# A change to a kernel

A Trainium2 kernel in raw Bass. Each change is traced through the code before it is run; then its result is given, and at the end why.

## The inputs

From the reference program:

~~~python
D_MODEL = 1024
BATCH = 1
SEQ = 1024
DEPTH = 1
D_MIX = D_MODEL
ROPE_THETA = 500000.0
Q_BLOCK = 128
NSA_HEADS = 8
NSA_KV_GROUPS = 2
NSA_HPG = NSA_HEADS // NSA_KV_GROUPS
NSA_HEAD_DIM = 64
NSA_ROPE_DIM = NSA_HEAD_DIM // 4
CMP_BLOCK = 32
CMP_STRIDE = 16
CMP_HIDDEN = 4 * NSA_HEAD_DIM
SLC_BLOCK = 64
SLC_TOPK = 16
WINDOW = 512
FORCE_SCORE = 1e9
MLA_HEADS = 8
MLA_NOPE_DIM = 64
MLA_ROPE_DIM = 32
MLA_V_DIM = 64
MLA_Q_RANK = 384
MLA_KV_RANK = 256
D_FF = 2816
ALPHA = (2.0 * DEPTH) ** 0.25
BETA = (8.0 * DEPTH) ** -0.25
N_MOD = 9
EPS = 1e-5
NSA_Q = NSA_HEADS * NSA_HEAD_DIM
NSA_KV = NSA_KV_GROUPS * NSA_HEAD_DIM
NSA_GATE = 3 * NSA_HEADS
IN_SIZES = [NSA_Q] + [NSA_KV] * 6 + [NSA_GATE, MLA_Q_RANK, MLA_KV_RANK, MLA_ROPE_DIM]
D_IN = sum(IN_SIZES)
kernel_name = "hymba_nsa_mla_macaron_deepnorm_adaln"
_drawn_inputs = setup_inputs
def setup_inputs(seed: int = 0) -> dict:
    key = jax.random.key(seed)
    ks = jax.random.split(key, 24)
    n = lambda k, shape, s: jax.random.normal(k, shape, jnp.float32) * s
    L = DEPTH
    return {
        "x": n(ks[0], (BATCH, SEQ, D_MODEL), 1.0),
        "c": n(ks[1], (BATCH, D_MODEL), 1.0),
        "w_ada": n(ks[2], (L, D_MODEL, N_MOD * D_MODEL), 0.25 * D_MODEL ** -0.5),
        "b_ada": n(ks[3], (L, N_MOD * D_MODEL), 0.01),
        "ln_g": 1.0 + n(ks[4], (L, 3, D_MODEL), 0.02),
        "ln_b": n(ks[5], (L, 3, D_MODEL), 0.02),
        "ffn1_wg": n(ks[6], (L, D_MODEL, D_FF), D_MODEL ** -0.5),
        "ffn1_wu": n(ks[7], (L, D_MODEL, D_FF), D_MODEL ** -0.5),
        "ffn1_wd": n(ks[8], (L, D_FF, D_MODEL), BETA * D_FF ** -0.5),
        "w_in": n(ks[9], (L, D_MODEL, D_IN), D_MODEL ** -0.5),
        "cmp_k_pos": n(ks[10], (L, CMP_BLOCK, NSA_HEAD_DIM), 0.02),
        "cmp_k_w1": n(ks[11], (L, CMP_BLOCK * NSA_HEAD_DIM, CMP_HIDDEN), (CMP_BLOCK * NSA_HEAD_DIM) ** -0.5),
        "cmp_k_w2": n(ks[12], (L, CMP_HIDDEN, NSA_HEAD_DIM), CMP_HIDDEN ** -0.5),
        "cmp_v_pos": n(ks[13], (L, CMP_BLOCK, NSA_HEAD_DIM), 0.02),
        "cmp_v_w1": n(ks[14], (L, CMP_BLOCK * NSA_HEAD_DIM, CMP_HIDDEN), (CMP_BLOCK * NSA_HEAD_DIM) ** -0.5),
        "cmp_v_w2": n(ks[15], (L, CMP_HIDDEN, NSA_HEAD_DIM), CMP_HIDDEN ** -0.5),
        "mla_q_norm": 1.0 + n(ks[16], (L, MLA_Q_RANK), 0.02),
        "mla_kv_norm": 1.0 + n(ks[17], (L, MLA_KV_RANK), 0.02),
        "mla_w_uq": n(ks[18], (L, MLA_Q_RANK, MLA_HEADS * (MLA_NOPE_DIM + MLA_ROPE_DIM)), MLA_Q_RANK ** -0.5),
        "mla_w_ukv": n(ks[19], (L, MLA_KV_RANK, MLA_HEADS * (MLA_NOPE_DIM + MLA_V_DIM)), MLA_KV_RANK ** -0.5),
        "w_out": n(ks[20], (L, D_MIX, D_MODEL), BETA * D_MIX ** -0.5),
        "ffn2_wg": n(ks[21], (L, D_MODEL, D_FF), D_MODEL ** -0.5),
        "ffn2_wu": n(ks[22], (L, D_MODEL, D_FF), D_MODEL ** -0.5),
        "ffn2_wd": n(ks[23], (L, D_FF, D_MODEL), BETA * D_FF ** -0.5),
    }
def setup_inputs(seed=0):
    import zlib
    import numpy as np
    out = dict(_drawn_inputs(seed))
    spreads = {}
    factors = {'b_ada': 7.767,
     'cmp_k_pos': 50.813,
     'cmp_k_w1': 3.713,
     'cmp_k_w2': 3.694,
     'cmp_v_pos': 64.0,
     'mla_q_norm': 8.0,
     'mla_kv_norm': 8.0}
    for name, (base, spread) in spreads.items():
        noise = np.random.default_rng([zlib.crc32(name.encode()), seed]).standard_normal(out[name].shape)
        drawn = base * np.exp(spread * noise) if base else spread * noise
        out[name] = __import__('jax').numpy.asarray(drawn.astype(out[name].dtype))
    for name, factor in factors.items():
        out[name] = (out[name] * factor).astype(out[name].dtype)
    return out
~~~

## The kernel

This version passes the check below. Parts that the changes do not touch are left out, as marked.

~~~python
from contextlib import ExitStack
import concourse.bass as bass
from concourse import mybir
F32 = mybir.dt.float32
F32R = mybir.dt.float32r
ALU = mybir.AluOpType
ACT = mybir.ActivationFunctionType
AX = mybir.AxisListType.X
P = 128
HALF = 512
T = 1024
D = 1024
TT = T // P
DC = D // P
D_FF = 2816
FC = D_FF // P
N_MOD = 9
ALPHA = 2.0 ** 0.25
EPS = 1e-5
HD = 64
HEADS = 8
GROUPS = 2
# ... lines 23 to 41 left out
CMP_PAD = 64
CMP_STRIDE = 16
CMP_BLOCK = 32
CMP_PAIRS = CMP_BLOCK // 2
CMP_HIDDEN = 4 * HD
WINDOW_BLOCKS = 4
MASKED = -1e30
NO_KEY = -1e20
class Scope:
    finished = []
    def __init__(self, nc, stage, side="left"):
        self.nc, self.stage, self.side, self.stack, self.sems = nc, stage, side, ExitStack(), []
# ... lines 54 to 59 left out
    def sb(self, name, shape, dt=F32):
        return self.stack.enter_context(self.nc.sbuf_tensor(f"{self.stage}_{name}", shape, dt, side=self.side))
    def ps(self, name, shape):
        return self.stack.enter_context(self.nc.psum_tensor(f"{self.stage}_{name}", shape, F32))
    def sem(self, name):
        self.sems.append(self.nc.alloc_semaphore(f"{self.stage}_{name}"))
        return self.sems[-1]
    def block(self):
        return self.stack.enter_context(self.nc.Block())
def constants(nc, ident, ones):
    with Scope(nc, "const") as s:
        filled = s.sem("filled")
        block = s.block()
        @block.gpsimd
        def _(pool):
            pool.memset(ones[:, :], 1.0)
            pool.memset(ident[:, :], 0.0).then_inc(filled, 1)
# ... lines 77 to 79 left out
def modulation(nc, c, w_ada, b_ada, x, ones, x_sb, shift, scale, gate_dram):
    with Scope(nc, "mod") as s:
# ... lines 82 to 86 left out
        part = s.sb("part", [P, N_MOD, D])
        cols = s.ps("cols", [P, 6, DC])
# ... lines 89 to 92 left out
        block = s.block()
        w_src = w_ada[0].rearrange("(p k) n -> p k n", k=DC)
        @block.sync
        def _(sp):
            sp.dma_start(c_col[:, :], c.rearrange("b (p k) -> (b p) k", k=DC)).then_inc(c_in, 16)
            sp.wait_ge(zeroed, 1)
            sp.dma_start(part[0:1, :, :], b_ada.rearrange("l (v n) -> l v n", n=D)).then_inc(b_in, 16)
# ... lines 100 to 113 left out
        def _(pool):
            pool.memset(part[:, :, :], 0.0).then_inc(zeroed, 1)
        @block.scalar
        def _(act):
# ... lines 118 to 124 left out
            for n in range(3):
                f = half_one[n]
                act.activation(gate[0:1, n, :], rows[0:1, 2 * n:2 * n + 2, :].rearrange("p a b -> p (a b)"),
                               ACT.Copy, scale=f, bias=f).then_inc(gate_made, 1)
        @block.vector
        def _(dve):
            dve.wait_ge(silu_done, 1)
            dve.wait_ge(b_in, 16)
            def weigh(v):
                for k in range(DC):
# ... lines 135 to 138 left out
                    dve.scalar_tensor_tensor(out=acc, in0=w[:, k, :], scalar=silu_c[:, k:k + 1], in1=acc,
                                             op0=ALU.mult, op1=ALU.add).then_inc(w_used, 1)
# ... lines 141 to 155 left out
def modulated_transpose(nc, stage, x_sb, shift, scale, ident, u_hi, u_lo, spill=None):
    with Scope(nc, stage) as s:
        u = s.sb("u", [P, 2, HALF])
        tp = s.ps("tp", [P, 4, HALF])
        turned, placed, hi_done, lo_done = s.sem("turned"), s.sem("placed"), s.sem("hi_done"), s.sem("lo_done")
        block = s.block()
# ... lines 162 to 170 left out
        def _(pe):
            for n, (c, h) in enumerate(units):
# ... lines 173 to 176 left out
                t.then_inc(turned, 1)
        @block.scalar
        def _(act):
            for n, (c, h) in enumerate(units):
                act.wait_ge(turned, n + 1)
# ... lines 182 to 185 left out
                else:
                    made = act.activation(u[:, n % 2, :], tp[:, n % 4, :], ACT.Identity, scale=scale[:, c:c + 1],
                                          bias=shift[:, c:c + 1])
# ... lines 189 to 193 left out
        def _(dve):
            for n, (c, h) in enumerate(units):
                dve.wait_ge(placed, n + 1)
                hi = u_hi[:, c, h * HALF:(h + 1) * HALF]
                dve.tensor_copy(hi, u[:, n % 2, :]).then_inc(hi_done, 1)
                dve.wait_ge(hi_done, n + 1)
                dve.tensor_tensor(u_lo[:, c, h * HALF:(h + 1) * HALF], u[:, n % 2, :], hi.bitcast(F32),
                                  ALU.subtract).then_inc(lo_done, 1)
def swiglu(nc, stage, wg, wu, wd, gate_dram, x_sb, u_hi, u_lo):
    with Scope(nc, stage) as s:
# ... lines 204 to 222 left out
        block = s.block()
# ... lines 224 to 226 left out
        def steps(eng, one, tail=None):
# ... lines 228 to 239 left out
        def _(sp):
# ... lines 241 to 250 left out
            steps(sp, load)
        @block.scalar
        def _(act):
            def hi_of(k, f, source, done):
                if after_first(f):
                    act.wait_ge(done, f * (TT if k == "d" else 1))
                act.activation(flat(hi[k]), source, ACT.Copy).then_inc(hi_ready[k], 1)
            def hidden(f, parity):
# ... lines 259 to 261 left out
                act.activation(h_hi[:, parity, :], h_f32[:, :], ACT.Copy).then_inc(h_hi_ready, 1)
            def step(f, parity):
# ... lines 264 to 276 left out
            steps(act, step)
            hidden(FC - 1, (FC - 1) % 2)
        @block.vector
        def _(dve):
            def lo_of(k, f, source):
                dve.wait_ge(hi_ready[k], f + 1)
                dve.tensor_tensor(flat(lo[k]), source, flat(hi[k]).bitcast(F32), ALU.subtract).then_inc(split[k], 1)
            def hidden(f, parity):
# ... lines 285 to 295 left out
                dve.tensor_tensor(h_lo[:, parity, :], h_f32[:, :], h_hi[:, parity, :].bitcast(F32),
                                  ALU.subtract).then_inc(h_split, 1)
            def add_down(f):
                for i in range(TT):
                    dve.wait_ge(y_done, f * TT + i + 1)
                    dve.tensor_tensor(x_sb[:, i, :], x_sb[:, i, :], y_ps[:, i % 2, :], ALU.add).then_inc(y_added, 1)
            def step(f, parity):
# ... lines 303 to 311 left out
            steps(dve, step)
# ... lines 313 to 315 left out
        def _(pe):
            def project(k, out, f, done):
                pe.wait_ge(split[k], f + 1)
                for c in range(DC):
                    for n, (w, u) in enumerate(((hi[k], u_hi), (hi[k], u_lo), (lo[k], u_hi))):
                        for h in range(2):
                            last = pe.matmul(out[:, h * HALF:(h + 1) * HALF], w[:, c, :], u[:, c, h * HALF:(h + 1) * HALF],
                                             start=(c == 0 and n == 0), stop=(c == DC - 1 and n == 2))
                last.then_inc(done, 1)
            def down(f, parity):
                pe.wait_ge(split["d"], f + 1)
                pe.wait_ge(h_split, f + 1)
                for i in range(TT):
                    if not (isinstance(f, int) and f == 0 and i < 2):
                        pe.wait_ge(y_added, f * TT + i - 1)
                    for n, (h, w) in enumerate(((h_hi, hi["d"]), (h_hi, lo["d"]), (h_lo, hi["d"]))):
                        for e in range(2):
                            last = pe.matmul(y_ps[:, i % 2, e * HALF:(e + 1) * HALF], h[:, parity, i * P:(i + 1) * P],
                                             flat(w)[:, e * HALF:(e + 1) * HALF], start=(n == 0), stop=(n == 2))
                    last.then_inc(y_done, 1)
            def step(f, parity):
# ... lines 337 to 344 left out
            steps(pe, step)
            down(FC - 1, (FC - 1) % 2)
def layer_norm(nc, stage, x_sb, g_dram, b_dram, out_dram=None):
    with Scope(nc, stage) as s:
# ... lines 349 to 356 left out
        step, scaled, shifted, stored = s.sem("step"), s.sem("scaled"), s.sem("shifted"), s.sem("stored")
        normed = s.sem("normed")
        block = s.block()
# ... lines 360 to 369 left out
        def _(dve):
            dve.memset(eps[:, :], EPS).then_inc(eps_set, 1)
            for i in range(TT):
                for h in range(2):
                    dve.bn_stats(stats[:, i, h, :], x_sb[:, i, h * HALF:(h + 1) * HALF]).then_inc(step, 1)
            for i in range(TT):
                dve.wait_ge(step, 2 * (i + 1))
                dve.bn_aggr(mv[:, i, :], stats[:, i, :, :].rearrange("p h s -> p (h s)")).then_inc(measured, 1)
            dve.wait_ge(rooted, 1)
            dve.reciprocal(rstd[:, :], std[:, :]).then_inc(step, 1)
            dve.wait_ge(step, 2 * TT + 1)
            for i in range(TT):
                dve.tensor_scalar(x_sb[:, i, :], x_sb[:, i, :], mv[:, i, 0:1], rstd[:, i:i + 1], ALU.subtract,
# ... lines 383 to 388 left out
                dve.tensor_tensor(x_sb[:, i, :], x_sb[:, i, :], b_row[:, :], ALU.add).then_inc(shifted, 1)
        @block.scalar
        def _(act):
            act.wait_ge(measured, TT)
            act.wait_ge(eps_set, 1)
            act.activation(std[:, :], mv[:, :, 1], ACT.Sqrt, bias=eps[:, 0:1]).then_inc(rooted, 1)
def project(nc, stage, w_dram, width, blocks, u_hi, u_lo, out, gate_dram=None):
    slots = 4
    with Scope(nc, stage) as s:
# ... lines 398 to 400 left out
        if gate_dram is not None:
            gate = s.sb("gate", [P, blocks * width])
        acc = s.ps("acc", [P, TT, HALF])
# ... lines 404 to 406 left out
        block = s.block()
# ... lines 408 to 415 left out
        def steps(eng, one):
            one(0)
            with eng.Fori(1, blocks - 1) as n:
                one(n)
            one(blocks - 1)
        if blocks == 2:
            def steps(eng, one):
# ... lines 423 to 425 left out
        def per_block(split_chunk, take):
            def one(n):
                for c in range(slots, DC):
                    split_chunk(n, c)
                more = not isinstance(n, int) or n < blocks - 1
# ... lines 431 to 438 left out
        def _(sp):
            if gate_dram is not None:
                sp.dma_start(gate[:, :], gate_dram.to_broadcast([P, blocks * width])).then_inc(gate_in, 16)
# ... lines 442 to 447 left out
            steps(sp, load)
        @block.scalar
        def _(act):
            def make_hi(n, c):
# ... lines 452 to 458 left out
                act.activation(hi[:, k, :], raw[:, k, :], ACT.Copy).then_inc(hi_ready, 1)
            def take(n):
                if gate_dram is None:
                    for i in range(TT):
                        act.wait_ge(row_done, n * TT + i + 1)
                        act.activation(out[:, i, bass.ds(n * width, width)], acc[:, i, 0:width],
                                       ACT.Copy).then_inc(taken, 1)
            for c in range(slots):
                make_hi(0, c)
            steps(act, per_block(make_hi, take))
        @block.vector
        def _(dve):
            def make_lo(n, c):
# ... lines 472 to 477 left out
                dve.tensor_tensor(lo[:, k, :], raw[:, k, :], hi[:, k, :].bitcast(F32), ALU.subtract).then_inc(split, 1)
            def take(n):
                if gate_dram is not None:
                    for i in range(TT):
                        dve.wait_ge(row_done, n * TT + i + 1)
                        at = out[:, i, bass.ds(n * width, width)]
                        dve.tensor_tensor(at, at, acc[:, i, 0:width], ALU.add).then_inc(taken, 1)
# ... lines 485 to 488 left out
            steps(dve, per_block(make_lo, take))
        @block.tensor
        def _(pe):
            def one(n):
                for c in range(DC):
                    pe.wait_ge(split, n * DC + c + 1)
                    for i in range(TT):
                        if c == 0 and later(n, 0):
                            pe.wait_ge(taken, (n - 1) * TT + i + 1)
                        for m, (u, w) in enumerate(((u_hi, hi), (u_hi, lo), (u_lo, hi))):
# ... lines 499 to 504 left out
            steps(pe, one)
def rope_rows(dve, at, heads, half, cos, sin, tmp, ticks):
    sem, n = ticks
# ... lines 508 to 517 left out
    dve.tensor_tensor(x1, a, b, ALU.subtract).then_inc(sem, 1)
    dve.tensor_tensor(x2, c, d, ALU.add).then_inc(sem, 1)
# ... lines 520 to 524 left out
        block = s.block()
# ... lines 526 to 538 left out
def sparse_keys(nc, stage, h, ident, k_hi, k_lo, v, x2):
    with Scope(nc, stage) as s:
        tp = s.ps("tp", [P, 4, HALF])
        turned, hi_done, lo_done, moved = s.sem("turned"), s.sem("hi_done"), s.sem("lo_done"), s.sem("moved")
        v_hi_done = s.sem("v_hi_done")
        block = s.block()
        keys = [(br, half) for br in range(2) for half in range(2)]
# ... lines 546 to 548 left out
        def _(pe):
            for n, (kind, half) in enumerate(keys + tokens):
                col = col_k[kind] if n < len(keys) else col_c[kind]
                if n >= 4:
                    pe.wait_ge(lo_done, 4 * (n - 3))
                for i in range(4):
                    t = pe.transpose(tp[:, n % 4, i * P:(i + 1) * P], h[:, 4 * half + i, col:col + P], ident[:, :])
                t.then_inc(turned, 1)
        @block.scalar
        def _(act):
            for n, (br, half) in enumerate(keys):
                act.wait_ge(turned, n + 1)
                for g in range(GROUPS):
                    for place in range(2):
                        act.activation(k_hi[place * HD:(place + 1) * HD, br, g, half * HALF:(half + 1) * HALF],
                                       tp[g * HD:(g + 1) * HD, n % 4, :], ACT.Copy).then_inc(hi_done, 1)
            for br in range(2):
                for g in range(GROUPS):
                    rows = h[:, :, col_v[br] + g * HD:col_v[br] + (g + 1) * HD]
                    act.activation(v[:, br, g, :, 0:HD], rows, ACT.Copy).then_inc(v_hi_done, 1)
            for n, (kv, half) in enumerate(tokens):
                act.wait_ge(turned, len(keys) + n + 1)
                for g in range(GROUPS):
                    for odd in range(2):
                        act.activation(x2[odd * HD:(odd + 1) * HD, kv, g, half * 256:(half + 1) * 256],
                                       tp[g * HD:(g + 1) * HD, n % 4, odd::2], ACT.Copy).then_inc(moved, 1)
        @block.vector
        def _(dve):
            for n, (br, half) in enumerate(keys):
                for g in range(GROUPS):
                    dve.wait_ge(hi_done, 4 * n + 2 * g + 2)
                    for place in range(2):
                        cols = slice(half * HALF, (half + 1) * HALF)
                        same = k_hi[g * HD:(g + 1) * HD, br, g, cols]
                        dve.tensor_tensor(k_lo[place * HD:(place + 1) * HD, br, g, cols], tp[g * HD:(g + 1) * HD, n % 4, :],
                                          same.bitcast(F32), ALU.subtract).then_inc(lo_done, 1)
            for n, (br, g) in enumerate((br, g) for br in range(2) for g in range(GROUPS)):
                dve.wait_ge(v_hi_done, n + 1)
                rows = h[:, :, col_v[br] + g * HD:col_v[br] + (g + 1) * HD]
                dve.tensor_tensor(v[:, br, g, :, HD:2 * HD], rows, v[:, br, g, :, 0:HD].bitcast(F32), ALU.subtract)
def compress(nc, stage, x2, pos, w1, w2, k_hi, k_lo, v):
    with Scope(nc, stage) as s:
        blocks = s.sb("blocks", [P, 2, CMP_PAIRS, GROUPS, CMP_PAD])
# ... lines 592 to 595 left out
        hid_ps = s.ps("hid_ps", [P, 2, 2, HALF])
        out_ps = s.ps("out_ps", [P, 3, HALF])
        w_in, w2_in, pos_in, padded = s.sem("w_in"), s.sem("w2_in"), s.sem("pos_in"), s.sem("padded")
        placed, hid_done, gelu_done, out_done = s.sem("placed"), s.sem("hid_done"), s.sem("gelu_done"), s.sem("out_done")
        hi_done = s.sem("hi_done")
        block = s.block()
# ... lines 602 to 612 left out
        def _(pool):
            pool.memset(blocks[:, :, :, :, N_CMP:CMP_PAD], 0.0).then_inc(padded, 1)
        @block.vector
        def _(dve):
            dve.wait_ge(pos_in, 32)
            for kv in range(2):
                for a in range(CMP_PAIRS):
                    tokens = x2[:, kv, :, a:a + 8 * (N_CMP - 1) + 1:8]
                    dve.tensor_scalar(blocks[:, kv, a, :, 0:N_CMP], tokens, pos_sb[:, kv, a:a + 1], None,
                                      ALU.add).then_inc(placed, 1)
            dve.wait_ge(hi_done, 1)
            keys = out_ps[:, 0, 0:GROUPS * CMP_PAD].rearrange("p (g n) -> p g n", g=GROUPS)
            dve.tensor_tensor(k_lo[:, :, :], keys, k_hi[:, :, :].bitcast(F32), ALU.subtract)
            for g in range(GROUPS):
                dve.wait_ge(hi_done, 2 + g)
                dve.tensor_tensor(v[0:CMP_PAD, g, HD:2 * HD], out_ps[0:CMP_PAD, 1 + g, 0:HD],
                                  v[0:CMP_PAD, g, 0:HD].bitcast(F32), ALU.subtract)
        @block.tensor
        def _(pe):
            pe.wait_ge(padded, 1)
            for kv in range(2):
                pe.wait_ge(w_in, 32)
                for m in range(2):
                    for a in range(CMP_PAIRS):
                        pe.wait_ge(placed, kv * CMP_PAIRS + a + 1)
                        last = pe.matmul(hid_ps[:, kv, m, 0:GROUPS * CMP_PAD], w1_sb[:, kv, a, m * P:(m + 1) * P],
                                         blocks[:, kv, a, :, :].rearrange("p g n -> p (g n)"),
# ... lines 640 to 643 left out
            for m in range(2):
                last = pe.matmul(out_ps[:, 0, 0:GROUPS * CMP_PAD], w2_sb[:, 0, m, :], hidden[:, 0, m, :],
# ... lines 646 to 648 left out
            for g in range(GROUPS):
                for m in range(2):
                    last = pe.matmul(out_ps[0:CMP_PAD, 1 + g, 0:HD], hidden[:, 1, m, g * CMP_PAD:(g + 1) * CMP_PAD],
# ... lines 652 to 654 left out
        def _(act):
# ... lines 656 to 661 left out
            keys = out_ps[:, 0, 0:GROUPS * CMP_PAD].rearrange("p (g n) -> p g n", g=GROUPS)
            act.activation(k_hi[:, :, :], keys, ACT.Copy).then_inc(hi_done, 1)
            for g in range(GROUPS):
                act.wait_ge(out_done, 2 + g)
                act.activation(v[0:CMP_PAD, g, 0:HD], out_ps[0:CMP_PAD, 1 + g, 0:HD], ACT.Copy).then_inc(hi_done, 1)
def masks(nc, stage, ident, ident_r, causal, window, compressed):
    with Scope(nc, stage) as s:
# ... lines 669 to 671 left out
        block = s.block()
# ... lines 673 to 684 left out
        def _(dve):
            dve.tensor_copy(ident_r[:, :], ident[:, :])
# ... lines 687 to 690 left out
def latents(nc, stage, h, ident, q_norm, kv_norm, q_hi, q_lo, kv_hi, kv_lo):
    with Scope(nc, stage) as s:
        g_col = s.sb("g_col", [P, 5])
        square = s.sb("square", [P, Q_RANK])
        sums = s.sb("sums", [P, 2, TT])
# ... lines 696 to 698 left out
        u = s.sb("u", [P, 2, HALF])
        tp = s.ps("tp", [P, 4, HALF])
        g_in, eps_set, summed, rooted, inverted = (s.sem(x) for x in ("g_in", "eps_set", "summed", "rooted", "inverted"))
        scaled, turned, placed, hi_done, lo_done = (s.sem(x) for x in ("scaled", "turned", "placed", "hi_done", "lo_done"))
        block = s.block()
# ... lines 704 to 711 left out
        def _(act):
            count = 0
            for n, (col, rank) in enumerate(sides):
                for i in range(TT):
                    if count:
                        act.wait_ge(summed, count)
                    act.activation(square[:, 0:rank], h[:, i, col:col + rank], ACT.Square,
                                   accum_out=sums[:, n, i:i + 1]).then_inc(summed, 1)
# ... lines 720 to 722 left out
            for n, (col, rank) in enumerate(sides):
                act.activation(root[:, n, :], sums[:, n, :], ACT.Sqrt, scale=1.0 / rank, bias=eps[:, 0:1]).then_inc(rooted, 1)
            act.wait_ge(g_in, 32)
            for m, (n, c, half) in enumerate(units):
                act.wait_ge(turned, m + 1)
                if m >= 2:
                    act.wait_ge(lo_done, m - 1)
                act.activation(u[:, m % 2, :], tp[:, m % 4, :], ACT.Copy, scale=g_col[:, 3 * n + c:3 * n + c + 1]).then_inc(placed, 1)
        @block.vector
        def _(dve):
# ... lines 733 to 736 left out
            for n, (col, rank) in enumerate(sides):
# ... lines 738 to 740 left out
            for m, (n, c, half) in enumerate(units):
                cols = slice(half * HALF, (half + 1) * HALF)
                hi, lo = ((q_hi, q_lo), (kv_hi, kv_lo))[n]
                dve.wait_ge(placed, m + 1)
                dve.tensor_copy(hi[:, c, cols], u[:, m % 2, :]).then_inc(hi_done, 1)
                dve.wait_ge(hi_done, m + 1)
                dve.tensor_tensor(lo[:, c, cols], u[:, m % 2, :], hi[:, c, cols].bitcast(F32), ALU.subtract).then_inc(lo_done, 1)
        @block.tensor
        def _(pe):
            pe.wait_ge(scaled, 2 * TT)
            for m, (n, c, half) in enumerate(units):
# ... lines 752 to 754 left out
                for i in range(4):
                    t = pe.transpose(tp[:, m % 4, i * P:(i + 1) * P], h[:, 4 * half + i, col:col + P], ident[:, :])
                t.then_inc(turned, 1)
def latent_up(nc, stage, h, w_uq, w_ukv, q_hi, q_lo, kv_hi, kv_lo, ukv_hi, ukv_lo, v):
    with Scope(nc, stage) as s:
# ... lines 760 to 764 left out
        q_ps = s.ps("q_ps", [P, 4, HALF])
        v_ps = s.ps("v_ps", [P, 4, HALF])
        landed, hi_ready, split = s.sem("landed"), s.sem("hi_ready"), s.sem("split")
        v_done, v_hi_done, v_lo_done, q_done, q_taken = (s.sem(x) for x in ("v_done", "v_hi_done", "v_lo_done", "q_done", "q_taken"))
        block = s.block()
        parts = [(ukv_raw, ukv_hi, ukv_lo, 2), (uq_raw, uq_hi, uq_lo, 3)]
# ... lines 771 to 776 left out
        def _(act):
            for m, (raw, hi, lo, chunks) in enumerate(parts):
                act.wait_ge(landed, 16 * (m + 1))
                for c in range(chunks):
                    act.activation(hi[:, c, :], raw[:, c, :], ACT.Copy).then_inc(hi_ready, 1)
            for i in range(TT):
                act.wait_ge(v_done, i + 1)
                act.activation(v[:, :, i, 0:HD], v_ps[:, i % 4, :].rearrange("p (h d) -> p h d", d=HD), ACT.Copy).then_inc(v_hi_done, 1)
            for n in range(2 * TT):
# ... lines 786 to 788 left out
                act.activation(at, q_ps[:, n % 4, 0:half_q], ACT.Copy, scale=MLA_SCALE).then_inc(q_taken, 1)
        @block.vector
        def _(dve):
            n = 0
            for raw, hi, lo, chunks in parts:
                for c in range(chunks):
                    n += 1
                    dve.wait_ge(hi_ready, n)
                    dve.tensor_tensor(lo[:, c, :], raw[:, c, :], hi[:, c, :].bitcast(F32), ALU.subtract).then_inc(split, 1)
            for i in range(TT):
                dve.wait_ge(v_hi_done, i + 1)
                dve.tensor_tensor(v[:, :, i, HD:2 * HD], v_ps[:, i % 4, :].rearrange("p (h d) -> p h d", d=HD),
                                  v[:, :, i, 0:HD].bitcast(F32), ALU.subtract).then_inc(v_lo_done, 1)
        @block.tensor
        def _(pe):
            pe.wait_ge(split, 2)
            for i in range(TT):
# ... lines 806 to 808 left out
                for c in range(2):
                    for m, (a, w) in enumerate(((kv_hi, ukv_hi), (kv_hi, ukv_lo), (kv_lo, ukv_hi))):
# ... lines 811 to 814 left out
            for n in range(2 * TT):
# ... lines 816 to 818 left out
                for c in range(3):
                    for m, (a, w) in enumerate(((q_hi, uq_hi), (q_hi, uq_lo), (q_lo, uq_hi))):
                        last = pe.matmul(q_ps[:, n % 4, 0:half_q], a[:, c, i * P:(i + 1) * P],
                                         w[:, c, e * half_q:(e + 1) * half_q], start=(c == 0 and m == 0), stop=(c == 2 and m == 2))
                last.then_inc(q_done, 1)
def rope_latent(nc, stage, h, table):
    with Scope(nc, stage) as s:
        half = ROPE_M // 2
        tmp = s.sb("tmp", [P, 4, HEADS * half])
        ticks = s.sem("ticks")
        block = s.block()
        @block.vector
        def _(dve):
            count = (ticks, 0)
            for i in range(TT):
# ... lines 834 to 839 stand in the diff
        self.keys = keys
        self.first_row = first_row
        self.key_of = key_of
        self.widths = widths
        self.mask_of = mask_of
        self.value_of = value_of
        self.out = out
        self.adds = adds
        self.gate = gate
        self.before = before
def attend(nc, stage, units, staging, ident, ident_r):
# ... lines 851 to 879 stand in the diff
        factor_g = s.sb("factor_g", [P, 4])
# ... lines 881 to 909 stand in the diff
                    for c0 in range(0, w, HALF):
                        c1 = min(c0 + HALF, w)
                        products = u.key_of(k, c0, c1 - c0)
                        for m, (q, key) in enumerate(products):
                            last = pe.matmul(scores[:, row % 2, c0:c1], q, key, start=(m == 0), stop=(m == len(products) - 1))
                            if m == 0:
                                for at, mask in u.mask_of(k):
                                    if c0 <= at < c1:
                                        pe.matmul(scores[:, row % 2, at:at + u.keys], ident_r[:, :], mask, start=False, stop=False)
                    last.then_inc(scored, 1)
                elif kind == "turn":
# ... lines 921 to 967 stand in the diff
        @block.vector
        def _(dve):
            guards = 0
# ... lines 971 to 979 stand in the diff
                    at = neg_max[:, n % 2, k:k + 1]
                    top = dve.reduce_max(at, scores[:, row % 2, 0:u.widths[k]], AX, negate=True)
                    if u.keys == CMP_PAD:
                        top.then_inc(guarded, 1)
                        guards += 1
                        dve.wait_ge(guarded, guards)
                        top = dve.tensor_scalar(at, at, -NO_KEY, None, ALU.min)
                    top.then_inc(maxed, 1)
# ... lines 988 to 1005 stand in the diff
                        dve.tensor_tensor(factor_g[:, :], factor[:, :], u.gate, ALU.mult).then_inc(tail, 1)
                        dve.wait_ge(tail, 3 * n + 3)
# ... lines 1008 to 1014 stand in the diff
                        guards += 1
                        dve.wait_ge(guarded, guards)
                        dve.tensor_tensor(u.out, u.out, weighted[:, :, :], ALU.add).then_inc(fin, 1)
                    else:
                        dve.tensor_tensor(u.out, joined[:, :, :], wide, ALU.mult).then_inc(fin, 1)
def sparse_attention(nc, stage, h, k_hi, k_lo, v, kc_hi, kc_lo, vc, gates, ident, ident_r, causal, window, compressed):
    with Scope(nc, stage) as s:
        q = s.sb("q", [P, 2, HPG, P], F32R)
        class Staging:
            def places(self, t, side):
                for odd in range(2):
                    own, other = slice(odd * HD, (odd + 1) * HD), slice((1 - odd) * HD, (2 - odd) * HD)
                    rows = side[own, 0:2 * P].rearrange("p (a n) -> p a n", a=2)
                    yield rows, q[own, t % 2, odd::2, :], q[other, t % 2, odd::2, :]
            def pe(self, pe, t, side):
                g, i = divmod(t, TT)
                for pair in range(2):
                    col = COL_Q + (g * HPG + 2 * pair) * HD
                    last = pe.transpose(side[:, pair * P:(pair + 1) * P], h[:, i, col:col + P], ident[:, :])
                return last
            def act(self, act, t, side):
                for rows, hi, lo in self.places(t, side):
                    last = act.activation(hi, rows, ACT.Copy, scale=NSA_SCALE)
                return last
            def dve(self, dve, t, side):
                for rows, hi, lo in self.places(t, side):
# ... lines 1041 to 1049 stand in the diff
            gate = gates[:, i, g * HPG * 3 + (1, 2, 0)[branch]:(g + 1) * HPG * 3:3]
            at = (g * TT + i) % 2
            if branch == 2:
                blocks, keys, base = [0], CMP_PAD, 0
                kh, kl = kc_hi[:, g, :], kc_lo[:, g, :]
                mask = [(0, compressed[:, i, :])]
                value = lambda j: vc[0:CMP_PAD, g, :]
            else:
                blocks = list(range(max(0, i - WINDOW_BLOCKS) if branch == 1 else 0, i + 1))
                keys, base = P, blocks[0] * P
                kh, kl = k_hi[:, branch, g, :], k_lo[:, branch, g, :]
                mask = [((len(blocks) - 1) * P, causal[:, :])]
                if branch == 1 and i >= WINDOW_BLOCKS:
                    mask.append((0, window[:, :]))
                value = lambda j: v[:, branch, g, j, :]
            def key_of(r, c0, w):
                return [(q[:, at, r, :], k[:, base + c0:base + c0 + w]) for k in (kh, kl)]
            return Unit(blocks, keys, lambda j: 0, key_of, [len(blocks) * keys] * 4, lambda r: mask, value, out,
                        branch > 0, gate, [g * TT + i] if branch == 0 else [])
        units = [unit(g, i, b) for g in range(GROUPS) for i in range(TT) for b in range(3)]
        attend(nc, stage + "a", units, Staging(), ident, ident_r)
def latent_attention(nc, stage, h, kv_hi, kv_lo, ukv_hi, ukv_lo, v, ident, ident_r, causal):
    with Scope(nc, stage) as s:
        k_hi = s.sb("k_hi", [P, 2, T], F32R)
        k_lo = s.sb("k_lo", [P, 2, T], F32R)
        q_hi = s.sb("q_hi", [P, 2, HALF], F32R)
        q_lo = s.sb("q_lo", [P, 2, HALF], F32R)
        class Staging:
            def pe(self, pe, what, side):
                if what[0] == "k":
                    _, head, half = what
                    for c in range(2):
                        for m, (w, a) in enumerate(((ukv_hi, kv_hi), (ukv_hi, kv_lo), (ukv_lo, kv_hi))):
                            last = pe.matmul(side[:, :], w[:, c, head * P:(head + 1) * P], a[:, c, half * HALF:(half + 1) * HALF],
                                             start=(c == 0 and m == 0), stop=(c == 1 and m == 2))
                    return last
                for r in range(4):
                    if what[0] == "q":
                        _, head, half = what
                        rows = h[:, 4 * half + r, COL_QM + head * MD:COL_QM + (head + 1) * MD]
                    else:
                        rows = h[:, 4 * what[1] + r, COL_KR - HD:COL_KR + ROPE_M]
                    last = pe.transpose(side[0:MD, r * P:(r + 1) * P], rows, ident[:, :])
                return last
            def places(self, what, side):
                if what[0] == "q":
                    _, head, half = what
                    return [(side[0:MD, :], q_hi[0:MD, half, :], q_lo[0:MD, half, :])]
                cols = slice(what[-1] * HALF, (what[-1] + 1) * HALF)
                if what[0] == "k":
                    b = what[1] % 2
                    return [(side[0:HD, :], k_hi[0:HD, b, cols], k_lo[0:HD, b, cols])]
                return [(side[HD:MD, :], k_hi[HD:MD, b, cols], k_lo[HD:MD, b, cols]) for b in range(2)]
            def act(self, act, what, side):
                for rows, hi, lo in self.places(what, side):
                    last = act.activation(hi, rows, ACT.Copy)
                return last
            def dve(self, dve, what, side):
# ... lines 1108 to 1116 stand in the diff
            col = COL_QM + head * HD
            out = h[:, 4 * half:4 * half + 4, col:col + HD]
            def key_of(r, c0, w):
                rows = slice(r * P, (r + 1) * P)
                hi, lo = q_hi[0:MD, half, rows], q_lo[0:MD, half, rows]
                return [(hi, k_hi[0:MD, b, c0:c0 + w]), (hi, k_lo[0:MD, b, c0:c0 + w]), (lo, k_hi[0:MD, b, c0:c0 + w])]
            before = [("k", head, half), ("q", head, half)]
            if head == 0:
                before = [("r", half)] + before
            widths = [(4 * half + r + 1) * P for r in range(4)]
            return Unit(blocks, P, lambda j: max(0, j - 4 * half), key_of, widths,
                        lambda r: [((4 * half + r) * P, causal[:, :])], lambda j: v[:, head, j, :], out, False, None, before)
        units = [unit(head, half) for head in range(HEADS) for half in range(2)]
        attend(nc, stage + "a", units, Staging(), ident, ident_r)
# ... lines 1131 to 1133 left out
        block = s.block()
# ... lines 1135 to 1141 left out
        block = s.block()
# ... lines 1143 to 1147 left out
        block = s.block()
# ... lines 1149 to 1155 left out
def layer(nc, x, c, w_ada, b_ada, ln_g, ln_b, ffn1_wg, ffn1_wu, ffn1_wd, w_in, cmp_k_pos, cmp_k_w1, cmp_k_w2,
# ... lines 1157 to 1159 left out
    gate_dram = nc.dram_tensor("gate_rows", [3, D], F32, kind="Internal").ap()
    x_dram = nc.dram_tensor("x_rows", [T, D], F32, kind="Internal").ap()
    norm_rows = lambda n: (ln_g[0, n:n + 1, :], ln_b[0, n:n + 1, :])
    with Scope(nc, "all") as a:
        ident = a.sb("ident", [P, P])
# ... lines 1165 to 1174 left out
        constants(nc, ident, ones)
        masks(nc, "masks", ident, ident_r, causal, window, compressed)
        load_rows(nc, "tables", [(table[:, :, :], rope_table)])
        with ExitStack() as h_alive:
            with Scope(nc, "mix_in", side="right") as r:
# ... lines 1180 to 1183 left out
                modulated_transpose(nc, "turn1", x_sb, shift[:, 0, :], scale[:, 0, :], ident, u_hi, u_lo)
                swiglu(nc, "ffn1", ffn1_wg, ffn1_wu, ffn1_wd, gate_dram[0:1, :], x_sb, u_hi, u_lo)
                layer_norm(nc, "norm1", x_sb, *norm_rows(0))
                modulated_transpose(nc, "turn2", x_sb, shift[:, 1, :], scale[:, 1, :], ident, u_hi, u_lo, (x_dram, x_out))
# ... lines 1188 to 1193 left out
            with Scope(nc, "sparse") as b:
# ... lines 1195 to 1200 left out
                with Scope(nc, "compress") as t:
                    x2 = t.sb("x2", [P, 2, GROUPS, HALF])
                    sparse_keys(nc, "keys", h, ident, k_hi, k_lo, v, x2)
                    compress(nc, "cmp", x2, (cmp_k_pos, cmp_v_pos), (cmp_k_w1, cmp_v_w1), (cmp_k_w2, cmp_v_w2),
                             kc_hi, kc_lo, vc)
                sparse_attention(nc, "nsa", h, k_hi, k_lo, v, kc_hi, kc_lo, vc, gates, ident, ident_r, causal, window,
                                 compressed)
            with Scope(nc, "latent") as b:
# ... lines 1209 to 1213 left out
                with Scope(nc, "queries") as t:
                    q_hi = t.sb("q_hi", [P, 3, T], F32R)
                    q_lo = t.sb("q_lo", [P, 3, T], F32R)
                    latents(nc, "rms", h, ident, mla_q_norm, mla_kv_norm, q_hi, q_lo, kv_hi, kv_lo)
                    latent_up(nc, "up", h, mla_w_uq, mla_w_ukv, q_hi, q_lo, kv_hi, kv_lo, ukv_hi, ukv_lo, v)
                rope_latent(nc, "rope2", h, table)
                latent_attention(nc, "mla", h, kv_hi, kv_lo, ukv_hi, ukv_lo, v, ident, ident_r, causal)
# ... lines 1221 to 1227 left out
            modulated_transpose(nc, "turn3", h, None, None, ident, u_hi, u_lo)
        project(nc, "out", w_out[0], HALF, 2, u_hi, u_lo, x_sb, gate_dram[1:2, :])
        layer_norm(nc, "norm2", x_sb, *norm_rows(1))
        modulated_transpose(nc, "turn4", x_sb, shift[:, 2, :], scale[:, 2, :], ident, u_hi, u_lo)
# ... lines 1232 to 1237 left out
def rope_rows_table():
    import numpy as np
    parts = []
    for width in (ROPE_N, ROPE_M):
# ... lines 1242 to 1244 left out
        parts += [np.cos(angle), np.sin(angle)]
    return np.concatenate(parts, axis=1).astype(np.float32)
def kernel(**inputs):
# ... lines 1248 to 1253 left out
    args = [nc.dram_tensor(name, a.shape, mybir.dt.from_np(a.dtype), kind="ExternalInput").ap() for name, a in arrays.items()]
    out = nc.dram_tensor("out_x", (1, T, D), F32, kind="ExternalOutput").ap()
# ... lines 1256 to 1258 left out
~~~

## The check

Each version is built for the chip and then run in the instruction-level simulator with its race detector on. The run must end, and the outputs must be finite and agree with the reference within bounds. A version can fail by a data race, a semaphore race, a deadlock, NaN or inf, wrong values, a read of memory that it has not written, or a refusal by the build. The simulator fills memory that was never written with NaN and refuses most reads of bytes that still belong to an earlier tile.

## Change 1, to the kernel above

~~~diff
--- before.py
+++ after.py
@@ -834,6 +834,9 @@
                 cos, sin = table[:, i, ROPE_N:ROPE_N + half], table[:, i, ROPE_N + half:ROPE_N + 2 * half]
                 at = h[:, i, COL_QM:COL_QM + HEADS * MD].rearrange("p (h d) -> p h d", d=MD)[:, :, HD:MD]
                 count = rope_rows(dve, at, HEADS, half, cos, sin, tmp, count)
+RING = 3
+LAG = 2
+SUMS = 2 * LAG + 2
 class Unit:
     def __init__(self, blocks, keys, first_row, key_of, widths, mask_of, value_of, out, adds, gate, before):
         self.blocks = blocks
@@ -851,29 +854,35 @@
     steps = []
     def ahead(n):
         return [("stage", n, x) for x in units[n].before] + [("score", n, r) for r in range(4)]
+    turned = []
+    def applied_block(which):
+        n, k = which
+        if k == 0 and n:
+            steps.append(("finish", n - 1, 0))
+        steps.append(("apply", n, k))
     steps += ahead(0)
     for n, u in enumerate(units):
         later = ahead(n + 1) if n + 1 < len(units) else []
         for k in range(len(u.blocks)):
             steps.append(("turn", n, k))
-            if k == 0 and n:
-                steps.append(("finish", n - 1, 0))
             share = -(-len(later) // (len(u.blocks) - k))
             steps += later[:share]
             later = later[share:]
-            if k:
-                steps.append(("apply", n, k - 1))
-        steps.append(("apply", n, len(u.blocks) - 1))
+            turned.append((n, k))
+            if len(turned) > LAG:
+                applied_block(turned.pop(0))
+    for block in turned:
+        applied_block(block)
     steps.append(("finish", len(units) - 1, 0))
+    ring_no = {x: m for m, x in enumerate(x for x in steps if x[0] in ("turn", "stage", "finish"))}
+    hi_no = {x: m for m, x in enumerate(x for x in steps if x[0] in ("turn", "stage"))}
     turn_no = {x: m for m, x in enumerate(x for x in steps if x[0] == "turn")}
-    side_no = {x: m for m, x in enumerate(x for x in steps if x[0] in ("stage", "finish"))}
-    stage_no = {x: m for m, x in enumerate(x for x in steps if x[0] == "stage")}
     with Scope(nc, stage) as s:
         exps = s.sb("exps", [P, 2, 4, T])
-        sums = s.sb("sums", [P, 2, 4])
+        sums = s.sb("sums", [P, SUMS, 4])
         neg_max = s.sb("neg_max", [P, 2, 4])
-        turned_hi = s.sb("turned_hi", [P, 2, HALF], F32R)
-        turned_lo = s.sb("turned_lo", [P, 2, HALF], F32R)
+        turned_hi = s.sb("turned_hi", [P, RING, HALF], F32R)
+        turned_lo = s.sb("turned_lo", [P, RING, HALF], F32R)
         out_sb = s.sb("out_sb", [P, 4, P])
         floor = s.sb("floor", [P, 4])
         factor = s.sb("factor", [P, 4])
@@ -881,29 +890,27 @@
         joined = s.sb("joined", [P, 4, HD])
         weighted = s.sb("weighted", [P, 4, HD])
         scores = s.ps("scores", [P, 2, T])
-        turn_ps = s.ps("turn_ps", [P, 2, HALF])
+        ring = s.ps("ring", [P, RING, HALF])
         out_ps = s.ps("out_ps", [P, HALF])
-        side_ps = s.ps("side_ps", [P, HALF])
         scored, maxed, exped, guarded = s.sem("scored"), s.sem("maxed"), s.sem("exped"), s.sem("guarded")
-        turn_done, turn_hi, turn_split = s.sem("turn_done"), s.sem("turn_hi"), s.sem("turn_split")
+        ring_full, hi_done, ring_free = s.sem("ring_full"), s.sem("hi_done"), s.sem("ring_free")
         applied, out_moved = s.sem("applied"), s.sem("out_moved")
-        side_done, side_hi, side_free = s.sem("side_done"), s.sem("side_hi"), s.sem("side_free")
         tail, fin = s.sem("tail"), s.sem("fin")
         block = s.block()
+        bank_of = lambda step: ring[:, ring_no[step] % RING, :] if step in ring_no else None
         @block.tensor
         def _(pe):
             for step in steps:
                 kind, n, k = step
                 u = units[n]
-                if kind in ("stage", "finish"):
-                    m = side_no[step]
-                    if m:
-                        pe.wait_ge(side_free, m)
+                bank = bank_of(step)
+                if step in ring_no and ring_no[step] >= RING:
+                    pe.wait_ge(ring_free, ring_no[step] - RING + 1)
                 if kind == "stage":
-                    staging.pe(pe, k, side_ps).then_inc(side_done, 1)
+                    staging.pe(pe, k, bank).then_inc(ring_full, 1)
                 elif kind == "score":
                     row = 4 * n + k
-                    pe.wait_ge(side_free, staging.needed(step, steps, side_no))
+                    pe.wait_ge(ring_free, ring_no[[x for x in steps if x[0] == "stage" and x[1] <= n][-1]] + 1)
                     if row >= 2:
                         pe.wait_ge(exped, row - 1)
                     w = u.widths[k]
@@ -921,47 +928,46 @@
                     j = turn_no[step]
                     first = u.first_row(u.blocks[k])
                     pe.wait_ge(exped, 4 * n + 4)
-                    if j >= 2:
-                        pe.wait_ge(turn_split, j - 1)
                     for r in range(first, 4):
-                        last = pe.transpose(turn_ps[0:u.keys, j % 2, r * P:(r + 1) * P],
+                        last = pe.transpose(bank[0:u.keys, r * P:(r + 1) * P],
                                             exps[:, n % 2, r, k * u.keys:(k + 1) * u.keys], ident[:, :])
-                    last.then_inc(turn_done, 1)
+                    last.then_inc(ring_full, 1)
                 elif kind == "apply":
                     j = turn_no[("turn", n, k)]
                     cols = slice(u.first_row(u.blocks[k]) * P, HALF)
-                    pe.wait_ge(turn_split, j + 1)
+                    pe.wait_ge(ring_free, ring_no[("turn", n, k)] + 1)
                     if k == 0 and n:
                         pe.wait_ge(out_moved, n)
                     for m, part in enumerate((turned_hi, turned_lo)):
-                        last = pe.matmul(out_ps[:, cols], u.value_of(u.blocks[k]), part[0:u.keys, j % 2, cols],
+                        last = pe.matmul(out_ps[:, cols], u.value_of(u.blocks[k]), part[0:u.keys, j % RING, cols],
                                          start=(k == 0 and m == 0), stop=(k == len(u.blocks) - 1 and m == 1))
                     last.then_inc(applied, 1)
                 else:
                     pe.wait_ge(out_moved, n + 1)
                     for r in range(4):
-                        last = pe.transpose(side_ps[:, r * P:(r + 1) * P], out_sb[:, r, :], ident[:, :])
-                    last.then_inc(side_done, 1)
+                        last = pe.transpose(bank[:, r * P:(r + 1) * P], out_sb[:, r, :], ident[:, :])
+                    last.then_inc(ring_full, 1)
         @block.scalar
         def _(act):
             for step in steps:
                 kind, n, k = step
                 u = units[n]
+                bank = bank_of(step)
                 if kind == "stage":
-                    act.wait_ge(side_done, side_no[step] + 1)
-                    staging.act(act, k, side_ps).then_inc(side_hi, 1)
+                    act.wait_ge(ring_full, ring_no[step] + 1)
+                    staging.act(act, k, bank).then_inc(hi_done, 1)
                 elif kind == "score":
                     row = 4 * n + k
                     act.wait_ge(maxed, row + 1)
                     act.activation(exps[:, n % 2, k, 0:u.widths[k]], scores[:, row % 2, 0:u.widths[k]], ACT.Exp,
-                                   bias=neg_max[:, n % 2, k:k + 1], accum_out=sums[:, n % 2, k:k + 1]).then_inc(exped, 1)
+                                   bias=neg_max[:, n % 2, k:k + 1], accum_out=sums[:, n % SUMS, k:k + 1]).then_inc(exped, 1)
                 elif kind == "turn":
                     j = turn_no[step]
                     cols = slice(u.first_row(u.blocks[k]) * P, HALF)
-                    act.wait_ge(turn_done, j + 1)
-                    if j >= 2:
-                        act.wait_ge(applied, j - 1)
-                    act.activation(turned_hi[0:u.keys, j % 2, cols], turn_ps[0:u.keys, j % 2, cols], ACT.Copy).then_inc(turn_hi, 1)
+                    act.wait_ge(ring_full, ring_no[step] + 1)
+                    if j >= RING:
+                        act.wait_ge(applied, j - RING + 1)
+                    act.activation(turned_hi[0:u.keys, j % RING, cols], bank[0:u.keys, cols], ACT.Copy).then_inc(hi_done, 1)
                 elif kind == "apply" and k == len(u.blocks) - 1:
                     act.wait_ge(applied, turn_no[("turn", n, k)] + 1)
                     act.activation(out_sb[:, :, :].rearrange("p r c -> p (r c)"), out_ps[:, :], ACT.Copy).then_inc(out_moved, 1)
@@ -971,9 +977,10 @@
             for step in steps:
                 kind, n, k = step
                 u = units[n]
+                bank = bank_of(step)
                 if kind == "stage":
-                    dve.wait_ge(side_hi, stage_no[step] + 1)
-                    staging.dve(dve, k, side_ps).then_inc(side_free, 1)
+                    dve.wait_ge(hi_done, hi_no[step] + 1)
+                    staging.dve(dve, k, bank).then_inc(ring_free, 1)
                 elif kind == "score":
                     row = 4 * n + k
                     dve.wait_ge(scored, row + 1)
@@ -988,18 +995,18 @@
                 elif kind == "turn":
                     j = turn_no[step]
                     cols = slice(u.first_row(u.blocks[k]) * P, HALF)
-                    dve.wait_ge(turn_hi, j + 1)
-                    dve.tensor_tensor(turned_lo[0:u.keys, j % 2, cols], turn_ps[0:u.keys, j % 2, cols],
-                                      turned_hi[0:u.keys, j % 2, cols].bitcast(F32), ALU.subtract).then_inc(turn_split, 1)
+                    dve.wait_ge(hi_done, hi_no[step] + 1)
+                    dve.tensor_tensor(turned_lo[0:u.keys, j % RING, cols], bank[0:u.keys, cols],
+                                      turned_hi[0:u.keys, j % RING, cols].bitcast(F32), ALU.subtract).then_inc(ring_free, 1)
                 elif kind == "finish":
                     if n:
                         dve.wait_ge(fin, n)
-                    dve.tensor_scalar(floor[:, :], sums[:, n % 2, :], 1e-30, None, ALU.max).then_inc(tail, 1)
+                    dve.tensor_scalar(floor[:, :], sums[:, n % SUMS, :], 1e-30, None, ALU.max).then_inc(tail, 1)
                     dve.wait_ge(tail, 3 * n + 1)
                     dve.reciprocal(factor[:, :], floor[:, :]).then_inc(tail, 1)
-                    dve.wait_ge(side_done, side_no[step] + 1)
-                    parts = side_ps[:, :].rearrange("p (r a d) -> p r d a", a=2, d=HD)
-                    dve.tensor_reduce(joined[:, :, :], parts, AX, ALU.add).then_inc(side_free, 1)
+                    dve.wait_ge(ring_full, ring_no[step] + 1)
+                    parts = bank[:, :].rearrange("p (r a d) -> p r d a", a=2, d=HD)
+                    dve.tensor_reduce(joined[:, :, :], parts, AX, ALU.add).then_inc(ring_free, 1)
                     dve.wait_ge(tail, 3 * n + 2)
                     by = factor
                     if u.gate is not None:
@@ -1008,7 +1015,7 @@
                         by = factor_g
                     else:
                         dve.sem_inc(tail, 1)
-                    dve.wait_ge(side_free, side_no[step] + 1)
+                    dve.wait_ge(ring_free, ring_no[step] + 1)
                     wide = by[:, :].unsqueeze(2).to_broadcast([P, 4, HD])
                     if u.adds:
                         dve.tensor_tensor(weighted[:, :, :], joined[:, :, :], wide, ALU.mult).then_inc(guarded, 1)
@@ -1041,9 +1048,6 @@
                     last = dve.scalar_tensor_tensor(out=lo, in0=rows, scalar=NSA_SCALE, in1=hi.bitcast(F32),
                                                     op0=ALU.mult, op1=ALU.subtract)
                 return last
-            def needed(self, step, steps, side_no):
-                tiles = [x for x in steps if x[0] == "stage" and x[1] <= step[1]]
-                return side_no[tiles[-1]] + 1
         def unit(g, i, branch):
             col = COL_Q + g * HPG * HD
             out = h[:, i, col:col + HPG * HD].rearrange("p (r d) -> p r d", d=HD)
@@ -1108,9 +1112,6 @@
                 for rows, hi, lo in self.places(what, side):
                     last = dve.tensor_tensor(lo, rows, hi.bitcast(F32), ALU.subtract)
                 return last
-            def needed(self, step, steps, side_no):
-                own = [x for x in steps if x[0] == "stage" and x[1] <= step[1]]
-                return side_no[own[-1]] + 1
         def unit(head, half):
             blocks = list(range(4 * half + 4))
             b = head % 2
~~~

### Trace

1. Hunks in order.
 - 834: adds RING=3, LAG=2, SUMS=6.
 - 851: "apply" trails "turn" through list `turned`; finish(n-1) moves to just before apply(n,0). `ring_no`, `hi_no` replace `side_no`, `stage_no`. `sums` becomes [P,6,4]; `turned_hi` and `turned_lo` get three slots.
 - 881: `turn_ps` (2 banks) and `side_ps` (1) become `ring` (3). `ring_full`, `hi_done`, `ring_free` replace six semaphores.
 - PE: the ring wait, the score wait on the last stage, stage, turn and finish on `bank`, apply on its new wait and turned slot.
 - ACT: waits renumbered, exp into `sums[n % SUMS]`, turned slots j % 3.
 - DVE: the same renumbering, floor reads `sums[n % SUMS]`, finish uses `ring_full` and `ring_free`.
 - Both `needed` methods go.

2. Schedule by hand, sparse case. Units 0, 1, 2 (i=0) have one block each and unit 3 (i=1, branch 0) has two. Steps: ahead(0); turn(0,0), ahead(1); turn(1,0), ahead(2); turn(2,0), ahead(3) with its stage, then `len(turned) > LAG` gives apply(0,0). Then turn(3,0), half of ahead(4), finish 0, apply(1,0). Then turn(3,1), the rest of ahead(4), finish 1, apply(2,0). In general turn j precedes apply j-2, and at the end the flush emits the last two applies, then finish of the last unit. Each unit n>=1 has one k==0 apply, so each finish occurs exactly once, after its own unit's last apply.

3. PSUM size and bank sharing. `scores` is 2*1024*4 = 8 KiB, four banks; `ring` three; `out_ps` one. The sum is eight banks, full and not over. Each ring slot is HALF fp32 = 2048 bytes, one bank, so two tenants never share a bank.

4. Can PE refill a bank early? PE waits `ring_free >= ring_no - 2`. Numbers 0, 1, 2 need nothing. Number 3 waits for 1, which is DVE's release of number 0. At m=20 it waits for 18, the release of number 17, the last user of bank 2. DVE releases once per stage, turn and finish, in the list's order, and its queue is strict FIFO. For stage and turn the DVE read waits `hi_done >= hi_no + 1`, so a release implies that ACT has read too. For finish only DVE reads. Refill is ordered behind both readers, and the ACT and DVE reads of one bank are serialized, so the PSUM collision rule in the Trainium skill's "PSUM — Partial Sum Buffer" is kept.

5. Do the counters name the right producer? PE bumps `ring_full` once on the last instruction of stage, turn and finish; only PE does so, and PE matmuls complete in program order. ACT bumps `hi_done` for stage and turn only, exactly the filter of `hi_no`. A finish therefore skips `hi_no` but takes a `ring_no`: with finish 0 between turns the two diverge by one, and each wait uses its own table. No semaphore here has two incrementing engines.

6. Turned slots, three deep. ACT at turn j>=3 waits `applied >= j - 2`, so applies 0..j-3 are finished. j=3 needs apply 0 only, whose slot 0 it overwrites; j=10 needs 8, so apply 7, slot 1. DVE writes `turned_lo[j % 3]` after `hi_done` of turn j, hence after the same wait. PE apply j reads both after `ring_free >= ring_no[turn]+1`, the subtract of that very turn. PE indexes by `j % RING` as well. The slots match on all three engines.

7. Can it deadlock? Turn 3 on ACT needs apply 0, and step 2 puts apply 0 before turn 3 in PE's stream; generally apply j-3 was emitted after turn j-1. Ring waits look three ring items back, all earlier steps. The score's ring wait takes the last stage with unit <= n; `ahead` puts stages before scores, so it is earlier. PE turn waits `exped 4n+4`, and the share arithmetic empties ahead(n) before turn(n,0). PE finish n waits `out_moved n+1`, bumped by ACT at the unit's last apply, an earlier step. Within one step the chains are PE→DVE→ACT for score and PE→ACT→DVE for turn. Every wait points backwards or along one acyclic chain, so some engine can always advance.

8. `out_sb` and `out_ps` are single. ACT writes `out_sb` for unit n after the last apply of n; finish(n-1), the reader, stands before apply(n,0) on PE. With a one-block unit the order is still finish(n-1), apply(n,0), ACT copy. `out_ps`: apply(n,0) waits `out_moved >= n`, the copy of unit n-1. Both are closed, even though two units' turns can be ahead.

9. Is `exps` with two slots enough with lag 2? Its readers are turns, not applies. Scores of n+2 are in PE's stream after turn(n+1,0), past every turn of n; exp waits for `maxed`, which waits for `scored`. The slot is free. `neg_max[n % 2]`: DVE writes row 4(n+2)+k after `scored`, and PE had waited `exped >= row-1`, so the exp of eight rows earlier is over.

10. `sums` now outlive more units. Worst case is three single-block units: finish 0 comes after part of ahead(4), so slots 0..4 are live and six suffice. Exp for unit 6 needs DVE's `maxed` for it, which DVE reaches only after floor of unit 0 and its `tail` wait. The read of sums is ordered behind the writer: DVE already waited `hi_done` of turn(n,0), and PE's transposes for that waited `exped 4n+4`. Slot 6 % 6 meets slot 0 only afterwards.

11. Delayed finish writes `h`. Sparse `out` covers the q columns of (g,i); its stage read is long before, and branches 1 and 2 add in order under `fin`. Latent out of head 1 covers offsets 64..128, overlapping q of heads 0 (0..96) and 1 (96..192); both are staged. Head h overlaps q of h' only for 96h' < 64h+64, so h' <= h. Lateness only widens these gaps. `q[t%2]`, `k_hi[b]` and `q_hi[half]` are read by scores alone, whose order against stages did not change.

12. DVE finish neighbours: `wait fin n`, floor, wait `tail 3n+1`, reciprocal, wait `ring_full`, reduce, wait `tail 3n+2`, gate product, then wait `ring_free ring_no+1` for its own reduce. Finishes run in unit order, so 3n arithmetic holds. `guards` is counted in the emitted order, mixed with score steps, so it stays consistent.

13. Operands: `bank` is `ring[:, i, :]`, a two-dimensional view used whole or sliced again in partitions 0:64, 64:96, 64:128 or 0:96, all on one bank. Transposes write r=first..3, and the readers take columns first*128 to 512 only. Stage matmuls begin with start, and nothing accumulates across ring tenants. Keys ("stage", n, tuple) are hashable. The name `block` in the flush loop is rebound later by `s.block()`, harmlessly.

14. SBUF growth is 2*2048 + 64 = 4160 bytes. The latent phase, with sizes taken where the declarations are left out: h 8*1976*4 = 63232, kv 16384, ukv 16384, v 32768, k 16384, q 8192, exps 32768, turned 12288, small attend tiles about 4272; the sum is 202672. Constants and tables come to roughly 7100, giving about 209800 against about 208 KiB. That fits by about 3 KB, but several of these declarations are left out, so this is an estimate, not a proof.

15. Weighing: no ordering hole appears. The riskiest new access is the refill of a ring bank whose last user may be any of three kinds; `pe.wait_ge(ring_free, ring_no[step] - RING + 1)` closes it. The next is the reused turned slot, closed by `act.wait_ge(applied, j - RING + 1)` together with the lag of two. The remaining doubt is the tight SBUF total, which would be a build refusal. The forecast is a pass.

Verdict before the run: it passes the check (chance of passing: 90 in 100).

### Result

The version passed the check.

## Why change 1 passed

A near version failed with a data race:

~~~text
RaceCondition: Single-core race (core 0)
WRITE(nsaa_sums) without proper synchronization with prior op READ(nsaa_sums) which is DVE instruction #808, but this WRITE is only synchronized with DVE instructions through #806.
Prior Instruction I-7994 : DVE TensorScalarPtr out=[dt.float32@nsaa_floor_set:[[4, 128], [1, 4]]] in=[dt.float32@nsaa_sums_set:[[8, 128], [1, 4]], 0.000000000000000000000000000001] op0=AluOpType.max reverse0=False op1=AluOpType.bypass reverse1=False apply_transpose=False is_tensor_scalar_addr=False is_scalar_tensor_tensor=False is_tensor_tensor_scan=False negate_second_output=False  update:S[nsaa_tail]++1
[cut]
~~~

From that version to this one:

~~~diff
--- before.py
+++ after.py
@@ -837,4 +837,5 @@
 RING = 3
 LAG = 2
+SUMS = 2 * LAG + 2
 class Unit:
     def __init__(self, blocks, keys, first_row, key_of, widths, mask_of, value_of, out, adds, gate, before):
@@ -857,7 +858,7 @@
     def applied_block(which):
         n, k = which
-        steps.append(("apply", n, k))
         if k == 0 and n:
             steps.append(("finish", n - 1, 0))
+        steps.append(("apply", n, k))
     steps += ahead(0)
     for n, u in enumerate(units):
@@ -879,5 +880,5 @@
     with Scope(nc, stage) as s:
         exps = s.sb("exps", [P, 2, 4, T])
-        sums = s.sb("sums", [P, 2, 4])
+        sums = s.sb("sums", [P, SUMS, 4])
         neg_max = s.sb("neg_max", [P, 2, 4])
         turned_hi = s.sb("turned_hi", [P, RING, HALF], F32R)
@@ -960,5 +961,5 @@
                     act.wait_ge(maxed, row + 1)
                     act.activation(exps[:, n % 2, k, 0:u.widths[k]], scores[:, row % 2, 0:u.widths[k]], ACT.Exp,
-                                   bias=neg_max[:, n % 2, k:k + 1], accum_out=sums[:, n % 2, k:k + 1]).then_inc(exped, 1)
+                                   bias=neg_max[:, n % 2, k:k + 1], accum_out=sums[:, n % SUMS, k:k + 1]).then_inc(exped, 1)
                 elif kind == "turn":
                     j = turn_no[step]
@@ -1001,5 +1002,5 @@
                     if n:
                         dve.wait_ge(fin, n)
-                    dve.tensor_scalar(floor[:, :], sums[:, n % 2, :], 1e-30, None, ALU.max).then_inc(tail, 1)
+                    dve.tensor_scalar(floor[:, :], sums[:, n % SUMS, :], 1e-30, None, ALU.max).then_inc(tail, 1)
                     dve.wait_ge(tail, 3 * n + 1)
                     dve.reciprocal(factor[:, :], floor[:, :]).then_inc(tail, 1)
~~~

The weakest place is the lifetime of a unit's `sums`. With `LAG = 2`, finish n is placed before apply(n+1,0), and that apply, outside the final flush, is emitted only once two later turns are out. In a run of single-block units the scores of unit n+4 are then already in every engine's list, so units n to n+4 hold sums at once: five sets. `SUMS = 2 * LAG + 2` gives six. Exp n+6 waits `maxed`, which DVE increments only after the floor of unit n and `dve.wait_ge(tail, 3 * n + 1)`.

The near version indexed `sums[:, n % 2, :]`, so unit n+2 could write its sums before the floor had read unit n's. Its message names a later rewrite of the same slot, by unit n+4: a write to `nsaa_sums` is ordered with DVE only through #806, while the read is #808, the `floor` instruction, whose input stride of 8 shows the two slots. The writer is not printed, but the ACT exp through `accum_out` is the only instruction in the code that writes `sums`. The rule, from code and message, is that a slot's rewrite must wait for its last read.

The near version also put apply(n,0) before finish n-1, so for a one-block unit ACT's copy into `out_sb` had no ordering against the finish transposes. The run stopped at `sums`; that second race is not run. Emitting finish first closes it.

On a chip. No chip run of this version is shown, and a pass in the simulator leaves that open.

The trace in hindsight. The forecast was right. Step 10 decided it: five live sets against six slots, with the floor ordered before the rewrite by DVE's `tail` wait and `maxed`. Step 8 closed the other place that the near version differed in.

Step 10 is false in "Worst case is three single-block units". Units 23 to 26 are four in a row: branch 2 of group 0, i=7, then all of i=0 in group 1. Finish 23 then follows the whole of ahead(27), still five live sets, so the conclusion holds.

Step 11 is false in "are read by scores alone": the DVE half of each stage also reads the high parts, through `hi.bitcast(F32)`. That read belongs to the stage itself, between its ACT write and its `ring_free` increment, so the conclusion holds.

Step 14 recounts correctly to 4160 and 202672, but rested on left-out declarations and a guess of roughly 7100; the pass settles that it fits.

To carry over. When a change delays a consumer by a lag, count for each buffer that consumer reads how many units the producer can start before the read, and check that the slots cover that number, and that the reader precedes the single-buffer overwrite in the emitted list.
